# A change to a kernel

A Trainium2 kernel in Tile. Each change is traced through the code before it is run; then its result is given, and at the end why.

## The inputs

From the reference program:

~~~python
D_MODEL = 1024
BATCH = 1
SEQ = 512
DEPTH = 1
GLA_HEADS = 4
GLA_DK = 128
GLA_DV = 256
GLA_GATE_RANK = 16
GLA_GATE_NORM = 16.0
GLA_CHUNK = 64
SWA_HEADS = 16
SWA_KV_HEADS = 4
SWA_HEAD_DIM = 64
SWA_WINDOW = 128
SWA_BLOCK = 128
ROPE_THETA = 500000.0
ROPE_DIM = SWA_HEAD_DIM // 4
PEER_HEADS = 8
PEER_NKEYS = 128
PEER_EXPERTS = PEER_NKEYS * PEER_NKEYS
PEER_QDIM = 256
PEER_TOPK = 16
PEER_TOKEN_BLOCK = 128
NORM_EPS = 1e-6
GLA_KW = GLA_HEADS * GLA_DK
GLA_VW = GLA_HEADS * GLA_DV
SWA_QW = SWA_HEADS * SWA_HEAD_DIM
SWA_KVW = SWA_KV_HEADS * SWA_HEAD_DIM
IN_SPLITS = (GLA_KW, GLA_KW, GLA_VW, GLA_VW, GLA_GATE_RANK, SWA_QW, SWA_KVW, SWA_KVW, D_MODEL, D_MODEL)
IN_WIDTH = sum(IN_SPLITS)
IN_SPLIT_POINTS = tuple(int(v) for v in np.cumsum(IN_SPLITS)[:-1])
kernel_name = 'hybrid_gla_swa_sink_peer'
_drawn_inputs = setup_inputs
def setup_inputs(seed: int = 0) -> dict:
    key = jax.random.key(seed)
    ks = jax.random.split(key, 17)
    f32 = jnp.float32
    nrm = lambda k, shape, scale: jax.random.normal(k, shape, f32) * scale
    return {
        'x': nrm(ks[0], (BATCH, SEQ, D_MODEL), 1.0),
        'norm_mix_g': 1.0 + nrm(ks[1], (DEPTH, D_MODEL), 0.02),
        'w_in': nrm(ks[2], (DEPTH, D_MODEL, IN_WIDTH), D_MODEL ** -0.5),
        'w_gk2': nrm(ks[3], (DEPTH, GLA_GATE_RANK, GLA_KW), GLA_GATE_RANK ** -0.5),
        'b_gk': nrm(ks[4], (DEPTH, GLA_KW), 0.1),
        'gla_norm_g': 1.0 + nrm(ks[5], (DEPTH, GLA_DV), 0.02),
        'q_norm_g': 1.0 + nrm(ks[6], (DEPTH, SWA_HEAD_DIM), 0.02),
        'k_norm_g': 1.0 + nrm(ks[7], (DEPTH, SWA_HEAD_DIM), 0.02),
        'attn_sinks': nrm(ks[8], (DEPTH, SWA_HEADS), 0.1),
        'w_branch_a': nrm(ks[9], (DEPTH, GLA_VW, D_MODEL), GLA_VW ** -0.5),
        'w_branch_b': nrm(ks[10], (DEPTH, SWA_QW, D_MODEL), SWA_QW ** -0.5),
        'w_out': nrm(ks[11], (DEPTH, D_MODEL, D_MODEL), D_MODEL ** -0.5),
        'norm_ffn_g': 1.0 + nrm(ks[12], (DEPTH, D_MODEL), 0.02),
        'w_peer_q': nrm(ks[13], (DEPTH, D_MODEL, PEER_HEADS * PEER_QDIM), D_MODEL ** -0.5),
        'peer_sub_keys': nrm(ks[14], (DEPTH, PEER_HEADS, 2, PEER_NKEYS, PEER_QDIM // 2), (PEER_QDIM // 2) ** -0.5),
        'peer_u': nrm(ks[15], (DEPTH, PEER_EXPERTS, D_MODEL), D_MODEL ** -0.5),
        'peer_v': nrm(ks[16], (DEPTH, PEER_EXPERTS, D_MODEL), D_MODEL ** -0.5),
    }
def setup_inputs(seed=0):
    import zlib
    import numpy as np
    out = dict(_drawn_inputs(seed))
    spreads = {}
    factors = {'norm_mix_g': 3.965,
     'b_gk': 4.169,
     'gla_norm_g': 8.0,
     'q_norm_g': 8.0,
     'k_norm_g': 8.0,
     'attn_sinks': 8.0,
     'norm_ffn_g': 8.0,
     'w_peer_q': 3.943,
     'peer_sub_keys': 3.952,
     'peer_u': 4.374,
     'peer_v': 3.92}
    for name, (base, spread) in spreads.items():
        noise = np.random.default_rng([zlib.crc32(name.encode()), seed]).standard_normal(out[name].shape)
        drawn = base * np.exp(spread * noise) if base else spread * noise
        out[name] = __import__('jax').numpy.asarray(drawn.astype(out[name].dtype))
    for name, factor in factors.items():
        out[name] = (out[name] * factor).astype(out[name].dtype)
    return out
~~~

## The kernel

This version passes the check below. Parts that the changes do not touch are left out, as marked.

~~~python
from contextlib import ExitStack
import numpy as np
import concourse.bass as bass
import concourse.tile as tile
from concourse import mybir
from concourse._compat import with_exitstack
F32 = mybir.dt.float32
F32R = mybir.dt.float32r
BF = mybir.dt.bfloat16
I32 = mybir.dt.int32
U32 = mybir.dt.uint32
AF = mybir.ActivationFunctionType
OP = mybir.AluOpType
AX = mybir.AxisListType
PSUM = bass.MemoryType.PSUM
DRAM = bass.MemoryType.DRAM
D = 1024
T = 512
NT = 4
KB = 8
EPS = 1e-6
NEG = -1e30
SM = dict(gmix=(0, 8), gffn=(8, 16), glag=(16, 18), bgk=(18, 22), qg=(22, 86), kg=(86, 150),
          sink=(150, 166), cos=(166, 198), sin=(198, 230))
NSM = 230
WB = (2, 3)
NGA = 5
NXU = 3
RS = (4, 7, 8, 10, 11, 11, 12, 12, 13, 13, 14, 14, 15, 15, 16, 16, 17, 17, 18, 18, 19, 19, 20, 20, 21, 21, 22, 22)
POOLLO = 8
DS = (1, 3, 5, 7, 9, 11, 13, 16)
LO = ((0, 2, 16, 0), (2, 2, 8, 32), (4, 4, 4, 48), (8, 8, 1, 64))
GH = [[f"gk{h}", f"gq{h}", f"gv{h}", f"gv{h}"] for h in range(4)]
UNITS = (["skv"] * 4 + ["glr"] + ["sq"] * 8 + ["gr"] * 8 + ["gb"] * 8
# ... lines 35 to 51 stand in the diff
XP_ = XG * XR
TG = 128 + XG
TB = 128 - XG
TD = T - TG
CT = 32
NCK = TD // CT
# ... lines 58 to 64 stand in the diff
    nc = tc.nc
    ctx.enter_context(tc.manual_schedule())
    P = ctx.enter_context(tc.tile_pool(name="keep", bufs=1, side="left"))
    PS = ctx.enter_context(tc.tile_pool(name="psum", bufs=1, space=PSUM))
    sF = ctx.enter_context(ExitStack())
    F = sF.enter_context(tc.tile_pool(name="front", bufs=1, side="right"))
    xt = F.tile([128, KB, T], F32, name="xt", tag="gr")
    sm = P.tile([128, NSM], F32, name="sm")
    nc.sync.dma_start(sm, smalls)
    def S(n):
        return sm[:, SM[n][0]:SM[n][1]]
    ones = F.tile([128, 128], F32, name="ones")
    nc.vector.memset(ones, 1.0)
    eps = P.tile([128, 1], F32, name="eps")
    nc.vector.memset(eps, EPS)
    jp = F.tile([128, 128], I32, name="jp")
    nc.gpsimd.iota(jp, pattern=[[1, 128]], base=0, channel_multiplier=-1)
    ident = P.tile([128, 128], F32, name="ident")
    nc.vector.tensor_scalar(ident, jp, 0.0, None, op0=OP.is_equal)
    DR = ctx.enter_context(tc.tile_pool(name="scratch", bufs=1, space=DRAM))
    g3 = DR.tile([NB // 4 * 128 * 512, 1], F32, name="g3")
    zero = F.tile([128, 128], F32, name="zero")
    nc.gpsimd.memset(zero, 0.0)
    zq = [0]
    def zero_fill():
        if zq[0] < 16:
            nc.sync.dma_start(g3.rearrange("(n p a b) c -> n p a (b c)", n=16, p=128, b=128)[zq[0]],
                              zero[:, None, :].to_broadcast([128, 8, 128]))
            zq[0] += 1
    class Stream:
        def __init__(self, nraw, nsp, ahead):
            self.src, self.raw, self.hi, self.sp = [], {}, {}, {}
            self.nraw, self.nsp, self.ahead = nraw, nsp, ahead
            self.nd = self.nh = self.ns = 0
            self.lo_eng = lambda u: nc.gpsimd
            self.defer, self.goal, self.more = False, 0, 0
        def tile(self, tag, dt, u, n):
            k = u - len(UNITS)
            if k >= 0 and k % (n + 1) == n:
                return Dn.tile([128, 1024], dt, name=f"{tag}{u}", tag=tag + "x", bufs=1)
            return P.tile([128, 1024], dt, name=f"{tag}{u}", tag=tag, bufs=n)
        def dmas(self, n):
            while self.nd < min(n, len(self.src)):
                r = self.tile("raw", F32, self.nd, self.nraw)
                nc.sync.dma_start(r, self.src[self.nd])
                self.raw[self.nd] = r
                self.nd += 1
        def his(self, n):
            while self.nh < min(n, len(self.src)):
                u = self.nh
                self.dmas(u + 1)
                hi = self.tile("whi", F32R, u, self.nsp)
                nc.scalar.copy(hi, self.raw[u])
                self.hi[u] = hi
                self.nh += 1
        def splits(self, n):
            while self.ns < min(n, len(self.src)):
                u = self.ns
                self.his(u + 1)
                r, hi = self.raw.pop(u), self.hi.pop(u)
                lo = P.tile([128, 1024], F32R, name=f"wlo{u}", tag="wlo", bufs=self.nsp)
                self.lo_eng(u).tensor_tensor(lo, r, hi.bitcast(F32), OP.subtract)
                self.sp[u] = (hi, lo)
                self.ns += 1
        def get(self, u):
# ... lines 130 to 135 left out
            return self.sp.pop(u)
    st = Stream(3, 3, 2)
    for i in range(len(UNITS)):
        st.src.append(wst[i])
    if uT is not None:
        for kind, b in DENSE:
            st.src.append(uT[b] if kind == "U" else vv[b])
# ... lines 143 to 156 left out
    def split(hi_ap, lo_ap, src, lo_eng=None, hi_eng=None):
        (hi_eng or nc.scalar.copy)(hi_ap, src)
        (lo_eng or nc.gpsimd).tensor_tensor(lo_ap, src, hi_ap.bitcast(F32), OP.subtract)
    def proj(w, act, n=T, c0=0, bank=None, each=None):
        whi, wlo = w
        ahi, alo = act
        ps = bank if bank is not None else mbank()
        whi = whi.rearrange("p (k c) -> p k c", k=KB)
        wlo = wlo.rearrange("p (k c) -> p k c", k=KB)
        for kb in range(KB):
            for i, (a, b) in enumerate(((whi, ahi), (whi, alo), (wlo, ahi))):
                nc.tensor.matmul(ps[:, :n], a[:, kb, :], b[:, kb, c0:c0 + n],
# ... lines 169 to 171 left out
        return ps
# ... lines 173 to 187 left out
    def newton(r, src, sc, m):
        nc.vector.tensor_scalar(m, src, sc, EPS, OP.mult, OP.add)
# ... lines 190 to 210 left out
    def x_norm():
        for kb in range(KB):
# ... lines 213 to 216 left out
            elif kb > 1:
# ... lines 218 to 231 left out
    H = (hhi, hlo)
# ... lines 233 to 284 left out
    def transpose_to(dst, srcs, tag):
# ... lines 286 to 288 left out
        nc.scalar.copy(dst, p[:, :len(srcs) * 128].rearrange("p (a b) -> p a b", b=128))
# ... lines 290 to 335 left out
    def fillers():
        while fill:
            fill.pop(0)()
        st.splits(st.goal)
        st.dmas(st.goal + st.nraw - st.ahead)
    def swa():
        st_ = {}
        def a(i):
# ... lines 344 to 357 left out
            if t:
                nc.scalar.copy(m, spv[:, :, 128:])
# ... lines 360 to 391 left out
        def c(i):
            t, kvb, hf = i // 4, (i // 2) % 2, i % 2
            pc, pp = st_.pop(i)
# ... lines 395 to 422 left out
    def step(n=1):
        for _ in range(n):
            while side:
# ... lines 426 to 428 left out
                except StopIteration:
                    side.pop(0)
# ... lines 431 to 434 left out
    def tick():
        wait[0] -= 1
        while wait[0] <= 0 and side:
            try:
                wait[0] += next(side[0]) or 4
            except StopIteration:
                side.pop(0)
        wait[0] = max(wait[0], 0)
    side.append(x_norm())
# ... lines 444 to 448 left out
    banks = [mbank() for _ in range(NT)]
# ... lines 450 to 455 left out
    side.append(k_prep())
    w = unit("glr")
    ps = proj(w, H, each=tick)
    glr = W.tile([16, T], F32, name="glr")
    nc.scalar.copy(glr, ps[0:16, :])
# ... lines 461 to 479 left out
    side.append(decay())
    for c in range(2):
        banks = [mbank() for _ in range(NT)]
# ... lines 483 to 487 left out
        side.append(q_prep(c))
    gr = F.tile([128, KB, T], F32, name="gr", tag="gr")
    NR = 3
    late, fill = [], []
    def gr_act(d):
        fill.append(lambda: nc.scalar.activation(gb[:, d], gr[:, d], AF.Tanh, scale=0.5))
        late.append(d)
    def gr_late():
        while fill:
            fill.pop(0)()
        while late:
            d = late.pop(0)
            nc.vector.scalar_tensor_tensor(gr[:, d], gb[:, d], 1.0, gr[:, d], OP.add, OP.mult)
    for d in range(8):
        w = unit("gr")
        if d == NR:
            flush()
            gb = F.tile([128, KB, T], F32, name="gb", tag="gb")
            side.append(swa())
            nm[0] = 3
            st.defer = True
        ps = proj(w, H, each=tick)
        nc.vector.tensor_tensor(gr[:, d], ps, rb, OP.mult)
# ... lines 511 to 515 left out
    for d in range(8):
# ... lines 517 to 519 left out
        ps = proj(w, H, each=tick)
        gr_late()
        nc.vector.tensor_tensor(gb[:, d], ps, rb, OP.mult)
        (fill.append if st.defer else lambda f: f())(lambda d=d: nc.scalar.activation(gb[:, d], gb[:, d], AF.Tanh, scale=0.5))
    flush()
    nm[0] = 4
    while fill:
        fill.pop(0)()
# ... lines 528 to 532 left out
    for i in range(2):
        a_ = G.tile([128, NT, 128], F32, name=f"am{i}")
        nc.gpsimd.memset(a_, 0.0)
        am.append(a_)
    qk, vh = {}, {}
    def rr_step(n=1):
        for _ in range(n):
            if side:
                g = side.pop(0)
                try:
                    next(g)
                    side.append(g)
# ... lines 545 to 553 left out
    def gla_units(h):
        for n in ("gk", "gq"):
            w = unit(f"{n}{h}")
            ps = proj(w, H)
            t_ = G.tile([128, T], F32, name=f"{n}{h}", tag=n, bufs=2)
            nc.vector.tensor_tensor(t_, ps, rb, OP.mult)
            qk[n, h] = t_
            yield
        banks = [mbank()[:, :256] for _ in range(NT)]
# ... lines 563 to 572 left out
    def gla(h):
# ... lines 574 to 593 left out
        nc.scalar.copy(dd, c8(e3)[:, :, 63])
# ... lines 595 to 611 left out
        nc.scalar.copy(A[0:64, :, 64:128], a[0:64, 1, :, 0:64])
# ... lines 613 to 621 left out
        nc.scalar.copy(ke, kp)
# ... lines 623 to 627 left out
        for t in range(3):
            n = G.tile([128, 256], F32, name="state", tag="state", bufs=3)
            if t == 0:
                nc.scalar.copy(n, s[:, 0])
            else:
                nc.vector.scalar_tensor_tensor(n, stt[t], dt[:, t:t + 1], s[:, t], OP.mult, OP.add)
            stt.append(n)
        yield
        for eb in range(2):
# ... lines 637 to 643 left out
            nc.scalar.copy(oT[:, 2 * h + eb], o)
            yield
        sqs = []
        for eb in range(2):
            s_ = G.tile([128, T], F32, name="gsq", tag="gt", bufs=3)
            nc.scalar.activation(s_, oT[:, 2 * h + eb], AF.Square)
            sqs.append(s_)
# ... lines 651 to 663 left out
    def wb_units(ds):
        for d in ds:
            w = unit("wb")
            ps = proj(w, (obh, obl), each=mid())
            nc.vector.scalar_tensor_tensor(gb[:, d], gb[:, d], 1.0, ps, OP.add, OP.mult)
            yield
    for _ in gla_units(0):
        pass
    side.append(gla(0))
    for _ in gla_units(1):
        rr_step(1)
    for _ in wb_units(range(0, WB[0])):
        rr_step(1)
    side.append(gla(1))
    for _ in gla_units(2):
        rr_step(1)
    for _ in wb_units(range(WB[0], WB[1])):
        rr_step(1)
    side.append(gla(2))
    for _ in gla_units(3):
        rr_step(1)
    side.append(gla(3))
    for _ in wb_units(range(WB[1], 8)):
# ... lines 687 to 689 left out
    def ga_unit(d):
        w = unit("ga")
        ps = proj(w, H, each=mid())
        gas[d] = gat[:, d] if d < 4 else gr[:, d - 4]
        nc.vector.tensor_tensor(gas[d], ps, rb, OP.mult)
# ... lines 695 to 697 left out
    oal = F.tile([128, KB, T], F32R, name="oal", tag="obl")
    def oa_split(d):
        nc.vector.scalar_tensor_tensor(oT[:, d], gr[:, d], 0.5, oT[:, d], OP.mult, OP.mult)
        split(oah[:, d], oal[:, d], oT[:, d], lo_eng=(nc.vector if d % 2 else nc.gpsimd))
    for d in range(NGA):
        ga_unit(d)
        rr_step(1)
        if d < 3:
            oa_split(2 * d)
            oa_split(2 * d + 1)
    flush()
    oa_split(6)
    oa_split(7)
    for d in range(NGA):
        ga_act(d)
    sG.close()
    sM = ctx.enter_context(ExitStack())
    M = sM.enter_context(tc.tile_pool(name="merge", bufs=1, side="right"))
    mh = P.tile([128, KB, T], F32R, name="mh", tag="hhi")
    ml = P.tile([128, KB, T], F32R, name="ml", tag="hlo")
    mrs = {}
    def wa_unit(d):
        w = unit("wa")
        ps = proj(w, (oah, oal))
        r = M.tile([128, T], F32, name="mr", tag="mr", bufs=8)
        nc.vector.scalar_tensor_tensor(r, gas.pop(d), 1.0, ps, OP.add, OP.mult)
        nc.vector.tensor_tensor(r, r, gb[:, d], OP.add)
        mrs[d] = r
    for d in range(8):
        wa_unit(d)
        if d + NGA < 8:
            ga_unit(d + NGA)
            ga_act(d + NGA)
        if d == 6:
            for e in range(7):
                split(mh[:, e], ml[:, e], mrs[e], lo_eng=(nc.vector if e % 2 else nc.gpsimd))
    split(mh[:, 7], ml[:, 7], mrs[7], lo_eng=nc.vector)
    x2 = F.tile([128, KB, T], F32, name="xt2", tag="gr")
    nc.sync.dma_start(x2, xT)
    sM.close()
    bt4 = F.tile([128, 4, T], F32, name="bt4", tag="Bt")
    x1 = F.tile([128, KB, T], F32, name="x1T", tag="A16")
    XP = ctx.enter_context(tc.tile_pool(name="xtok", bufs=1, side="left"))
    ssq = PS.tile([128, 512], F32, name="ssq2", tag="S2")
    xtok = XP.tile([128, D], F32, name="xtok")
    xtk2 = XP.tile([128, D], F32, name="xtk2", tag="xtk2")
    x2d = DR.tile([XP_, D], F32, name="x2d")
    x1s = DR.tile([128, NT, D], F32, name="x1s")
    x1t = F.tile([128, NT, D], F32, name="x1t", tag="gb")
    sR = ctx.enter_context(ExitStack())
# ... lines 748 to 756 stand in the diff
    def x1_tail(d):
        if d >= 6:
            nc.tensor.matmul(ssq, ones, sqs.pop(d), start=(d == 6), stop=(d == 7))
        p = PS.tile([128, NT, 128], F32, name="tp", tag="PT" if d % 2 else "O")
        for t in range(NT):
            nc.tensor.transpose(p[:, t], x1[:, d, t * 128:(t + 1) * 128], ident)
        return p
    for d in range(9):
        if d < 8:
            w = unit("wo")
            ps = proj(w, (mh, ml))
            nc.vector.scalar_tensor_tensor(x1[:, d], ps, 0.5, x2[:, d], OP.mult, OP.add)
            s = bt4[:, d % 4]
            nc.scalar.activation(s, x1[:, d], AF.Square)
            g = S("gffn")[:, d:d + 1]
            nc.scalar.activation(xuh[:, d], x1[:, d], AF.Copy, scale=g)
            nc.vector.scalar_tensor_tensor(xul[:, d], x1[:, d], g, xuh[:, d].bitcast(F32), OP.mult, OP.subtract)
            if 0 < d < 7:
                nc.vector.tensor_tensor(s, s, sqs.pop(d - 1), OP.add)
            sqs[d] = s
        if d:
            p = x1_tail(d - 1)
            if d < 8:
                nc.scalar.copy(x1t[:, :, (d - 1) * 128:d * 128], p)
    xh = P.tile([128, KB, T], F32R, name="xh", tag="hhi")
    xl = P.tile([128, KB, T], F32R, name="xl", tag="hlo")
    tables(LNEXP)
    rb = F.tile([128, T], F32, name="rb2", tag="rb")
    nc.scalar.activation(rb, ssq, AF.Ln, bias=eps, scale=1.0 / D)
    nc.scalar.activation(rb, rb, AF.Exp, scale=-0.5)
    newton(rb, ssq, 1.0 / D, xtok[:, T:])
    nc.scalar.copy(x1t[:, :, 7 * 128:], p)
    nc.sync.dma_start(x1s, x1t)
    xn0 = F.tile([128, KB, 256], F32, name="xn0", tag="gr")
    XN, XU = (xh, xl), (xuh, xul)
    misc = XP.tile([128, 512], F32, name="misc")
    qpt = [xtk2[:, 0:T], xtk2[:, T:], misc[:, 0:T]]
    hr, qps = {}, {}
    def xn_hi(kb):
        h = bt4[:, kb % 4]
        nc.vector.scalar_tensor_tensor(h, x1[:, kb], S("gffn")[:, kb:kb + 1], rb, OP.mult, OP.mult)
        nc.scalar.copy(xh[:, kb], h)
        hr[kb] = h
    def xn_lo(kb):
        eng = nc.vector if kb in (1, 3, 6) else nc.gpsimd
        eng.tensor_tensor(xl[:, kb], hr[kb], xh[:, kb].bitcast(F32), OP.subtract)
        h = hr.pop(kb)
        nc.scalar.copy(xn0[:, kb, 0:128], h[:, 0:128])
        nc.scalar.copy(xn0[:, kb, 128:128 + XP_].rearrange("p (r t) -> p r t", t=XG),
                       h[:, None, 128:TG].to_broadcast([128, XR, XG]))
    def xtok_fill(dst, c, n, hf):
        p = PS.tile([128, 512], F32, name="tp", tag="PT" if hf else "O")
        for i in range(4):
            nc.tensor.transpose(p[0:n, i * 128:(i + 1) * 128], xn0[:, hf * 4 + i, c:c + n], ident)
        nc.scalar.copy(dst[0:n, hf * 512:(hf + 1) * 512], p[0:n, :])
    vt, it, w1, w2 = slot(name="vals"), slot(U32, "idx"), slot(name="w1"), slot(name="w2")
    vals, idx = [[x[:, i * 512:(i + 1) * 512].rearrange("p (t h k) -> p t h k", t=NT, h=8) for i in range(2)] for x in (vt, it)]
    s2t = [w1[:, i * 128:(i + 1) * 128] for i in range(4)]
    cdt = [x[:, 512:800].rearrange("p (t c) -> p t c", t=NT) for x in (w1, w2)]
    c2t = [(w1, w2)[i // 2][:, 800 + i % 2 * 72:872 + i % 2 * 72] for i in range(4)]
    posu = w2[:, 0:512].bitcast(U32).rearrange("p (t h k) -> p t h k", t=NT, h=8)
    def top16(jobs):
        for v, ix, src, tmp in jobs:
            nc.vector.max(v[:, 0:8], src)
        for v, ix, src, tmp in jobs:
            nc.vector.max_index(ix[:, 0:8], v[:, 0:8], src)
        for v, ix, src, tmp in jobs:
            nc.vector.match_replace(tmp, v[:, 0:8], src, NEG)
        for v, ix, src, tmp in jobs:
            nc.vector.max(v[:, 8:16], tmp)
        for v, ix, src, tmp in jobs:
            nc.vector.max_index(ix[:, 8:16], v[:, 8:16], tmp)
    def scores(hp):
# ... lines 830 to 836 stand in the diff
            h = hp // 2
            cd = cdt[h % 2]
            for a0, na, nb, o in ((0, 2, 16, 0), (2, 2, 8, 32), (4, 4, 4, 48), (8, 8, 1, 64)):
                (nc.vector if h == 7 else nc.gpsimd).tensor_tensor(
                    cd[:, :, o:o + na * nb].rearrange("p t (a b) -> p t a b", b=nb),
                    va[:, :, hh - 1, a0:a0 + na, None].to_broadcast([128, NT, na, nb]),
                    va[:, :, hh, None, 0:nb].to_broadcast([128, NT, na, nb]), OP.add)
    def cands(h):
        top16([(best[:, t, h], posu[:, t, h], cdt[h % 2][:, t], c2t[t]) for t in range(NT)])
    for hp in range(17):
        if hp < 16:
            w = unit("wpq")
            ps = proj(w, XU if hp < NXU else XN)
            if hp == 0:
                xn_hi(0)
            if hp < NXU:
                nc.vector.tensor_tensor(qpt[hp], ps, rb, OP.mult)
            else:
                nc.scalar.copy(qpt[hp % 2], ps)
            qps[hp] = qpt[hp if hp < NXU else hp % 2]
            if hp == 0:
                for kb in range(1, KB):
                    xn_hi(kb)
                    xn_lo(kb - 1)
                xn_lo(KB - 1)
        if hp:
            scores(hp - 1)
        if hp % 2 and hp >= 3:
            cands((hp - 3) // 2)
        if hp == NXU - 1:
            for hf in range(4):
                xtok_fill((xtok, xtk2)[hf // 2], hf // 2 * 128, (128, XP_)[hf // 2], hf % 2)
            nc.sync.dma_start(x2d, xtk2[0:XP_, :])
            sF.close()
            Dn = ctx.enter_context(tc.tile_pool(name="dense", bufs=1, side="right"))
            R = sR.enter_context(tc.tile_pool(name="route", bufs=1, side="left"))
            gate = R.tile([128, NT, 8, 16], F32, name="gate")
            best = gate
            idf = R.tile([128, NT, 2, 16, 8], BF, name="idf")
            idd = R.tile([128, NT, 16, 8], BF, name="idd")
            iof = R.tile([128, 128], F32, name="iof")
# ... lines 878 to 883 stand in the diff
            for c_, steps in ((c16, ((0, 16, 1, 0),)), (clo, LO)):
                for a0, na, st_, b0 in steps:
                    nc.gpsimd.iota(c_[:, a0:a0 + na], pattern=[[st_, na], [0, 8]], base=b0, channel_multiplier=0,
# ... lines 887 to 893 stand in the diff
    def tree(dst, m):
        for n in (1, 2, 4):
            nc.vector.tensor_tensor(m[:, 0::2 * n], m[:, 0::2 * n], m[:, n::2 * n], OP.add)
            if n < 4:
                yield
        nc.vector.tensor_tensor(dst, m[:, 0], m[:, 8], OP.add)
    pb = R.tile([128, 2, NT, 128], BF, name="pb")
    pbf = pb.rearrange("p s t x -> p s (t x)")
    def kh(v):
        return v.rearrange("p (t k h) -> p t k h", t=NT, h=8)
    def positions():
        pf = posu.rearrange("p t h k -> p (t h k)")
        sl = [slot(dt, "pt_") for dt in (F32, F32, U32)]
        i3, i1, q, q2, m = sl[0][:, 0:512], sl[0][:, 512:], sl[1][:, 0:512], sl[1][:, 512:], sl[2][:, 0:512]
        nc.vector.tensor_scalar(i3, pf, 64.0, 0.75, OP.is_ge, OP.mult)
        nc.vector.tensor_scalar(i1, pf, 32.0, None, OP.is_ge)
        nc.vector.scalar_tensor_tensor(q, pf, 48.0, i3, OP.is_ge, OP.add)
        yield
        nc.vector.scalar_tensor_tensor(q2, q, 0.5, i1, OP.mult, OP.add)
        nc.vector.tensor_scalar(m, q2, -8.0, 15.0, OP.mult, OP.add)
        nc.vector.tensor_tensor(m, m, pf, OP.bitwise_and)
        nc.vector.tensor_copy(kh(pbf[:, 1]), m.rearrange("p (t h k) -> p t k h", t=NT, h=8))
    def eq_mult(t, sd):
        eq = R.tile([128, 16, 128], BF, name="eq", tag="eq", bufs=1)
        e4 = eq.rearrange("p a (k h) -> p a k h", h=8)
        pk = pb[:, sd, t].rearrange("p (k h) -> p k h", h=8)
        nc.vector.tensor_tensor(e4, pk[:, None].to_broadcast([128, 16, 16, 8]),
                                (c16 if sd else clo)[:, :, None, :].to_broadcast([128, 16, 16, 8]),
                                OP.is_equal if sd else OP.is_ge)
        ix = idf[:, t, 1] if sd else idd[:, t]
        nc.vector.tensor_tensor(e4, e4, ix[:, :, None, :].to_broadcast([128, 16, 16, 8]), OP.mult)
        return eq
    def decode(t):
        ij = R.tile([128, 2, 128], F32, name="ij", tag="ij", bufs=2)
        for sd in range(2):
            eq = eq_mult(t, sd)
            yield
            yield from tree(ij[:, sd], eq)
        gf = gate[:, t].rearrange("p h k -> p k h")
        if t == 0:
            nc.vector.scalar_tensor_tensor(eidx, ij[:, 0], 128.0, ij[:, 1], OP.mult, OP.add)
            nc.vector.tensor_copy(wgt.rearrange("p (k h) -> p k h", h=8), gf)
            return
        if t == 3:
            nc.vector.tensor_copy(w3.rearrange("p (k h) -> p k h", h=8), gf)
            place(ij)
            return
        gk = R.tile([128, 128], F32, name="gkh", tag="gkh")
        nc.vector.tensor_copy(gk.rearrange("p (k h) -> p k h", h=8), gf)
        if t == 1:
# ... lines 944 to 954 left out
        nc.scalar.copy(ijg, p)
# ... lines 956 to 959 left out
    scs, heads = [], [[] for _ in range(8)]
# ... lines 961 to 976 left out
    def scatter(h, k):
# ... lines 978 to 984 left out
        heads[h].append(i)
# ... lines 986 to 995 left out
    def xfer(us):
        dma[0] += us / DUTY
    def onehot(n):
        t, t0 = divmod(TG + 4 * n, 128)
        ijg = ijgs[t]
        o = slot(F32, "oh").rearrange("p (s k x) -> p s k x", s=2, k=4)
# ... lines 1002 to 1007 left out
    def gmm(n):
        c, q = divmod(n, CQ)
        if gout:
            gout.pop(0)()
        if q == 0:
            gbs[c] = Dn.tile([128, 128, CT], F32, name="gbuild", tag="gbuf", bufs=2)
        o = hot.pop(n)
# ... lines 1015 to 1017 left out
        nc.scalar.copy(gbs[c].rearrange("p i t -> p t i")[:, q * 4:q * 4 + 4, :], p)
        if q == CQ - 1:
            g = gbs.pop(c).rearrange("p (q i) t -> p q (i t)", i=4)
            def put(x):
                nc.sync.dma_start(gd[x:x + 4, :, c].rearrange("q j x -> j q x"), g[:, x:x + 4])
                xfer(0.9)
            gout.extend([lambda x=x: put(x) for x in range(0, 32, 4)])
    def route():
        b32 = gate.rearrange("p t h k -> p (t h) k")
        for i in range(2):
            for sd in range(2):
                nc.scalar.copy(idf[:, :, sd, :, 4 * i:4 * i + 4], idx[i][:, :, sd::2, :].rearrange("p t h a -> p t a h"))
        nc.scalar.copy(idd[:, :, 0], idf[:, :, 0, 0])
# ... lines 1031 to 1073 left out
        for i in range(AHEAD):
# ... lines 1075 to 1078 left out
        for i in range(NGR):
# ... lines 1080 to 1086 left out
            if i + AHEAD < NGR:
                onehot(i + AHEAD)
# ... lines 1089 to 1092 left out
        while gout:
            gout.pop(0)()
    late, early, used, acc2 = [False], [0], [-1], []
    turn, nxt, born = [0], [], {}
# ... lines 1097 to 1101 left out
    def gather():
        slots = [("v", s_) for s_ in range(128)] + [("y", s_) for s_ in range(XS)]
        n_ = len(slots)
        use = {"v": (128, hd, wgt, eidx), "y": (XP_, hd2, wgt2, eid2)}
        xs_ = {"v": xtok}
# ... lines 1107 to 1109 left out
        def issue(k):
            nonlocal grp, n
            while n < min(n_, k + (3 if late[0] else 2)):
                for i in range(min(2 if late[0] else 1, n_ - n)):
                    if late[0]:
                        if i == 0:
                            grp = Dn.tile([128, 2, 2 * D], F32, name="rows", tag="gbuf", bufs=2)
                        rows[n] = grp[:, i]
                    else:
                        rows[n] = R.tile([128, 2 * D], F32, name="row", tag="er", bufs=2)
                        early[0] = n + 1
                    born[n] = turn[0]
                    m, ix = use[slots[n][0]][0::3]
                    nc.gpsimd.indirect_dma_start(
                        out=rows[n][0:m, :], out_offset=None, in_=uv_rows,
                        in_offset=bass.IndirectOffsetOnAxis(ap=ix[0:m, slots[n][1]:slots[n][1] + 1], axis=0))
                    n += 1
                    pool[0] += 1.27
                    xfer(2.54)
        issue(0)
        nxt[:] = [0]
        yield
        for k in range(n_ + 1):
            if k:
                kind, s_ = slots[k - 1]
                m, h_, w_, _ = use[kind]
                cur = rows.pop(k - 1)[0:m, D:]
                if kind == "y" and s_ == 0:
                    acc["y"] = Lt.tile([128, D], F32, name="accy")
                    nc.vector.tensor_scalar(acc["y"][0:m, :], cur, h_[0:m, 0:1], None, op0=OP.mult)
                else:
                    a_ = acc[kind][0:m, :]
                    nc.vector.scalar_tensor_tensor(a_, cur, h_[0:m, s_:s_ + 1], a_, OP.mult, OP.add)
                if kind == "v" and s_ == 127:
                    nc.sync.dma_start(out[0:128, :], acc["v"])
                dve[0] += 1.31
                if k == early[0]:
                    early[0] = 0
                issue(k)
                nxt[:] = [k] if k < n_ else []
                yield
            if k == 112:
                xs_["y"] = Lt.tile([128, D], F32, name="xtk3")
                nc.sync.dma_start(xs_["y"][0:XP_, :], x2d)
            if k < n_:
                kind, s_ = slots[k]
                m, h_, w_, _ = use[kind]
                cur, hc = rows[k][0:m, 0:D], h_[0:m, s_:s_ + 1]
                nc.vector.scalar_tensor_tensor(cur, cur, 1.0, xs_[kind][0:m, :], OP.mult, OP.mult, accum_out=hc)
                nc.scalar.activation(hc, hc, AF.Gelu)
                nc.scalar.activation(hc, hc, AF.Copy, scale=w_[0:m, s_:s_ + 1])
                dve[0] += 1.22
                used[0] = k
                nxt.clear()
                yield
        acc2.append(acc["y"])
    ring, gts, wrs, ws, accs = {}, {}, {}, {}, {}
    later = []
    def get(kind, b):
        assert DENSE[pos[0] - base] == (kind, b)
# ... lines 1170 to 1200 stand in the diff
        i = nc.sync.dma_start(g[:, NCK - NSC:], g3.rearrange("(q p x) c -> q p (x c)", p=128, x=512)[q]).ins
        if q == 0:
            assert not scs
# ... lines 1204 to 1225 stand in the diff
        cs = slice(c * 128, (c + 1) * 128)
        for i, (v_, a) in enumerate(((vh_, hi), (vh_, lo), (vl_, hi))):
            nc.tensor.matmul(accs[c][:, 0:TD], v_[:, cs], a, start=(first and i == 0), stop=(last and i == 2))
    def v_step(b, first, last):
        w = get("V", b)
        for c in range(8) if first else range(7, -1, -1):
            v_mm(c, b, w, first, last)
        ws.pop(b)
        pe[0] += 24 * (TD / 2400 + 0.014)
    base = len(UNITS)
    def lo_eng(u):
        if u - base < POOLLO:
            return nc.gpsimd
        dve[0] += 1.142
        return nc.vector
    st.lo_eng, st.more = lo_eng, 1
    r_ = route()
    per = NGR / (N0 - LEAD - TAIL - 3) / KB
    due = [0.0]
    def feed():
        due[0] += per
        while due[0] >= 1:
            due[0] -= 1
            next(r_, None)
    def pump():
        for x in (dve, dma, pool):
            x[0] = max(x[0], pe[0] - SLACK)
# ... lines 1253 to 1259 stand in the diff
                if used[0] > u:
                    break
    def sum_phase(ph):
# ... lines 1263 to 1273 stand in the diff
            a = accs[c][:, 0:TD]
            later.append(lambda c=c, a=a: add(c, a) if ph else nc.scalar.copy(yT[:, c], a))
    def finish(c):
        z = yT[:, c]
        nc.vector.tensor_tensor(z, z, accs[c][:, 0:TD], OP.add)
        def tr():
            p = PS.tile([128, 4, 128], F32, name="yt", tag=BANKS[c])
            cs = slice(c * 128, (c + 1) * 128)
            for t in range(1, NT):
                n = TB if t == 1 else 128
                a = 128 * t - TG + 128 - n
                nc.tensor.transpose(p[0:n, t], z[:, a:a + n], ident)
            nc.vector.tensor_tensor(xr[0:TB, 1, cs], xr[0:TB, 1, cs], p[0:TB, 1], OP.add)
            nc.vector.tensor_tensor(xr[:, 2:4, cs], xr[:, 2:4, cs], p[:, 2:4], OP.add)
            if c % 4 == 0:
                ch = slice(c * 128, (c + 4) * 128)
                for t in range(1, NT):
                    n = TB if t == 1 else 128
                    nc.sync.dma_start(out[(t + 1) * 128 - n:(t + 1) * 128, ch], xr[0:n, t, ch])
        return tr
    BANKS = ("S2", "S2", "PT", "O", "M2", "M3", "M0", "M1")
# ... lines 1295 to 1304 stand in the diff
            for _ in range(RS.count(b)):
                next(r_)
            if b == RS[-1]:
                side.append(gather())
            if b == N0 - TAIL - 4:
                for _ in r_:
                    pass
                late[0] = True
            if b == N0 - TAIL - 1:
                while early[0]:
                    step()
                sR.close()
                Lt = ctx.enter_context(tc.tile_pool(name="late", bufs=1, side="right"))
                yT = Lt.tile([128, 8, TD], F32, name="yT")
            if b == N0 - GL:
                g_load(0)
                g_load(1)
            pool[0] = max(pool[0], pe[0] - SLACK)
            k = round(len(scs) / max(N0 - GL - 1 - b, 1) + (b % 2 - 0.5) / 2)
            for x in scs[:k]:
                scatter(*x)
            del scs[:k]
            if b >= RS[-1]:
                pump()
        while later:
            later.pop(0)()
        big = PS.tile([128, 2, 512], F32, name="oacc", tag="S2")
# ... lines 1332 to 1348 stand in the diff
                flush()
                xr = Dn.tile([128, 4, D], F32, name="xr", tag="gbuf", bufs=2)
                nc.sync.dma_start(xr[0:TB, 1], x1s[XG:, 1])
                nc.sync.dma_start(xr[0:XG, 0], x1s[0:XG, 1])
                nc.sync.dma_start(xr[:, 2:4], x1s[:, 2:4])
        if not end:
            sum_phase(ph)
    wl_ = [get("V", NB - 2), get("V", NB - 1)]
    trs = []
    for c in range(7, -1, -1):
        for i in range(2):
            v_mm(c, NB - 2 + i, wl_[i], False, i == 1)
        trs.append(finish(c))
        if len(trs) > 2:
            trs.pop(0)()
        if c == 3:
            for hf in range(2):
                ch = slice(hf * 512, (hf + 1) * 512)
                ps = PS.tile([128, 512], F32, name="xo", tag=f"M{1 - hf}")
                nc.tensor.matmul(ps[0:XG, :], sel[0:XP_, :], acc2[0][0:XP_, ch], start=True, stop=True)
                nc.vector.tensor_tensor(xr[0:XG, 0, ch], xr[0:XG, 0, ch], ps[0:XG, :], OP.add)
            nc.sync.dma_start(out[128:TG, :], xr[0:XG, 0])
    for f in trs:
        f()
def layout(inputs):
    f = np.float32
    A = {k: np.asarray(v) for k, v in inputs.items()}
    x = A["x"][0]
    win = A["w_in"][0]
    o = np.cumsum([0, 512, 512, 1024, 1024, 16, 1024, 256, 256, 1024, 1024])
    gq, gk, gv, gr, _, sq, sk, sv, ga, gb = [win[:, o[j]:o[j + 1]] for j in range(10)]
    heads = []
    for b in range(8):
        h = 8 * (b // 4) + b % 4
        heads += [h, h + 4]
    cols = np.concatenate([np.arange(h * 64, h * 64 + 64) for h in heads])
    sq = sq[:, cols]
    def ws(w):
        n = w.shape[1] // 128
        return w.reshape(8, 128, n, 128).transpose(2, 1, 0, 3).reshape(n, 128, 1024)
    def tm(w, kk):
        n = w.shape[1]
        return w.reshape(8 // kk, kk, 128, n).transpose(0, 2, 1, 3).reshape(8 // kk, 128, kk * n)
    parts = {"gr": ws(gr), "gb": ws(gb), "ga": ws(ga), "wa": ws(A["w_branch_a"][0]), "wb": ws(A["w_branch_b"][0][cols]),
             "wo": ws(A["w_out"][0]), "wpq": ws(A["w_peer_q"][0]), "glr": ws(win[:, o[4]:o[4] + 128]),
             "sq": np.concatenate([tm(sq[:, :512], 2), tm(sq[:, 512:], 2)]),
             "skv": tm(np.concatenate([sk, sv], 1), 2)}
    for h in range(4):
        parts[f"gk{h}"] = ws(gk[:, h * 128:h * 128 + 128])
        parts[f"gq{h}"] = ws(gq[:, h * 128:h * 128 + 128])
        parts[f"gv{h}"] = tm(gv[:, h * 256:h * 256 + 256], 4)
    n, wst = {}, []
    for u in UNITS:
        wst.append(parts[u][n.get(u, 0)])
# ... lines 1403 to 1414 left out
    return {
# ... lines 1416 to 1419 left out
        "keysT": C(A["peer_sub_keys"][0].reshape(16, 128, 128).transpose(2, 0, 1)),
# ... lines 1421 to 1424 left out
def kernel(**inputs):
# ... lines 1426 to 1429 left out
    for name, a in layout(inputs).items():
        arrays[f"in_{name}_dram"] = a
        args.append(nc.dram_tensor(f"in_{name}_dram", a.shape, mybir.dt.from_np(a.dtype), kind="ExternalInput").ap())
    args.append(nc.dram_tensor("out_0_dram", (T, D), F32, kind="ExternalOutput").ap())
# ... lines 1434 to 1437 left out
~~~

## The check

Each version is built for the chip and then run in the instruction-level simulator with its race detector on. The run must end, and the outputs must be finite and agree with the reference within bounds. A version can fail by a data race, a semaphore race, a deadlock, NaN or inf, wrong values, a read of memory that it has not written, or a refusal by the build. The simulator fills memory that was never written with NaN and refuses most reads of bytes that still belong to an earlier tile. Tile gives a tile its slot at its first write; tiles of one tag take their slots in the order in which the code first writes them, while other ready work may be reordered; a deadlock over slots is found when the kernel is built. The race detector takes semaphore waits and drains, with what follows from them, as order. Queue order serves between TensorE's matmuls and transposes, except in the row-tile case below; on another engine it does not order a compute instruction's write after an earlier compute instruction's read, whatever the distance. It also counts as data races, when nothing orders them, two engines on one PSUM bank and 32-partition quadrant, reads included; two matmuls from different row tiles of one tiling mode into one bank and quadrant; and two Pool instructions in which different Q7 cores both read or both write the same 16 partitions, the cores being counted from each operand's start partition. A wait on an engine's compute instruction covers its earlier compute instructions. Most reads of SBUF or PSUM bytes last written under another tensor's name are refused, padding included.

## Change 1, to the kernel above

~~~diff
--- before.py
+++ after.py
@@ -35,17 +35,15 @@
          + GH[0] + GH[1] + ["wb"] * WB[0] + GH[2] + ["wb"] * (WB[1] - WB[0]) + GH[3] + ["wb"] * (8 - WB[1])
          + ["ga"] * NGA + ["wa", "ga"] * (8 - NGA) + ["wa"] * NGA + ["wo"] * 8 + ["wpq"] * 16)
 NB = 128
-N0 = 102
-NRING = 17
-NHR = 9
-NOO = 6
-AHEAD = 5
+N0 = 92
+NRP = 11
+NOO = 4
+AHEAD = 3
 LEAD = 23
 TAIL = 3
 SLACK = 3.0
 DUTY = 0.97
 GL = 3
-WA = 3
 XG = 32
 XR = 128 // XG
 XS = -(-128 // XR)
@@ -58,7 +56,7 @@
 NSC = 128 // CT
 NGR = (TD - 128) // 4
 CQ = CT // 4
-PHASES = [(0, N0)] + [(b, min(b + NRING + NHR, NB)) for b in range(N0, NB, NRING + NHR)]
+PHASES = [(0, N0), (N0, N0 + 20), (N0 + 20, NB)]
 DENSE = [(kind, b) for lo, hi in PHASES for kind in "UV" for b in range(lo, hi)]
 @with_exitstack
 def tile_block(ctx, tc, xT, wst, smalls, wgk2, keysT, uT, vv, uv_rows, out):
@@ -748,9 +746,9 @@
     RA = sR.enter_context(tc.tile_pool(name="work", bufs=1, side="left"))
     def slot(dt=F32, name="oo", n=1024):
         return RA.tile([128, n], dt, name=name, tag="oo", bufs=NOO)
-    ky = [slot(name="ky").rearrange("p (a b) -> p a b", b=128) for _ in range(2)]
-    for i in range(2):
-        nc.sync.dma_start(ky[i], keysT[:, 8 * i:8 * i + 8])
+    ky = {i: xtok[:, i * 128:(i + 1) * 128] for i in range(NXU - 1)}
+    for i in ky:
+        nc.sync.dma_start(ky[i], keysT[:, i])
     sqs = {}
     xuh = F.tile([128, KB, T], F32R, name="xuh", tag="obh")
     xul = F.tile([128, KB, T], F32R, name="xul", tag="obl")
@@ -830,7 +828,7 @@
         qp = qps.pop(hp)
         sc = PS.tile([128, NT, 128], F32, name="sc", tag="PT" if hp % 2 else "O")
         for t in range(NT):
-            nc.tensor.matmul(sc[:, t], qp[:, t * 128:(t + 1) * 128], ky[hp // 8][:, hp % 8, :], start=True, stop=True)
+            nc.tensor.matmul(sc[:, t], qp[:, t * 128:(t + 1) * 128], ky[hp], start=True, stop=True)
         va, ix, hh = vals[hp // 8], idx[hp // 8], hp % 8
         top16([(va[:, t, hh], ix[:, t, hh], sc[:, t], s2t[t]) for t in range(NT)])
         if hp % 2:
@@ -878,6 +876,9 @@
             nc.gpsimd.iota(iof, pattern=[[1, 128]], base=0, channel_multiplier=0, allow_small_or_imprecise_dtypes=True)
             qb = Dn.tile([128, 4096], F32, name="qb", tag="gbuf", bufs=2)
             qpt = [qb[:, i * T:(i + 1) * T] for i in range(2)]
+            kys = qb[:, 2 * T:2 * T + 2048].rearrange("p (a b) -> p a b", b=128)
+            nc.sync.dma_start(kys[:, NXU - 1:], keysT[:, NXU - 1:])
+            ky.update({i: kys[:, i] for i in range(NXU - 1, 16)})
         if hp == 9:
             c16 = R.tile([128, 16, 8], BF, name="c16")
             clo = R.tile([128, 16, 8], BF, name="clo")
@@ -887,7 +888,7 @@
                                    allow_small_or_imprecise_dtypes=True)
     cands(7)
     gd = DR.tile([NB // 4, 128, NCK - NSC, 4 * CT], F32, name="gd")
-    hs = DR.tile([N0 - NRING, 128, TD], F32, name="hs")
+    hs = DR.tile([N0 // 2 - NRP, 128, 2 * TD], F32, name="hs")
     eidx, eid2 = [misc[:, a:b].bitcast(I32) for a, b in ((0, 128), (384, 384 + XS))]
     wgt, hd, wgt2, hd2 = [misc[:, a:b] for a, b in ((128, 256), (256, 384), (384 + XS, 384 + 2 * XS),
                                                     (384 + 2 * XS, 384 + 3 * XS))]
@@ -1170,31 +1171,30 @@
         pos[0] += 1
         xfer(1.27)
         return st.get(pos[0] - 1)
-    def spilled(b):
-        return NRING <= b < N0
     def h_step(b, each=None):
         w = get("U", b)
         bank = PS.tile([128, 512], F32, name="hp", tag=f"M{b % 2}")
         ps = proj(w, XN, n=TD, c0=TG, bank=bank, each=each)
-        if spilled(b):
-            g = Dn.tile([128, TD], F32, name="hw", tag="hw", bufs=3)
-        elif b < N0 or (b - N0) % (NRING + NHR) < NRING:
-            g = ring[b] = Dn.tile([128, TD], F32, name="ring", tag="ring", bufs=NRING)
-        else:
-            g = ring[b] = Lt.tile([128, TD], F32, name="hr", tag="hr", bufs=NHR)
-        nc.scalar.activation(g, ps[:, :TD], AF.Gelu)
+        p = b // 2
+        spill = NRP <= p < N0 // 2
+        if b % 2 == 0:
+            if spill:
+                ring[p] = Dn.tile([128, 2, TD], F32, name="hw", tag="hw", bufs=2)
+            else:
+                ring[p] = Dn.tile([128, 2, TD], F32, name="ring", tag="ring", bufs=NRP)
+        nc.scalar.activation(ring[p][:, b % 2], ps[:, :TD], AF.Gelu)
         pe[0] += 24 * (TD / 2400 + 0.014)
-        if spilled(b):
-            nc.scalar.dma_start(hs[b - NRING], g)
-            xfer(0.5)
+        if spill and b % 2:
+            nc.scalar.dma_start(hs[p - NRP], ring.pop(p).rearrange("p i t -> p (i t)"))
+            xfer(0.9)
         for f in later[:2]:
             f()
         del later[:2]
-    def h_load(b):
-        if spilled(b):
-            ring[b] = Lt.tile([128, TD], F32, name="hr", tag="hr", bufs=NHR)
-            nc.sync.dma_start(ring[b], hs[b - NRING])
-            xfer(0.5)
+    def h_load(p):
+        if NRP <= p < N0 // 2:
+            ring[p] = Dn.tile([128, 2, TD], F32, name="ring", tag="ring", bufs=NRP)
+            nc.sync.dma_start(ring[p].rearrange("p i t -> p (i t)"), hs[p - NRP])
+            xfer(0.9)
     def g_load(q):
         g = Lt.tile([128, NCK, 4 * CT], F32, name="gt", tag="gt", bufs=2)
         nc.sync.dma_start(g[:, 0:NCK - NSC], gd[q])
@@ -1204,22 +1204,22 @@
             after(i, 7)
         xfer(1.8)
         gts[q] = g
-    def w_a(b):
-        if b % 4 == 1 and 4 < b and b // 4 + 1 < NB // 4:
-            g_load(b // 4 + 1)
-        g = gts[b // 4].rearrange("p c (i t) -> p c i t", t=CT)[:, :, b % 4, :]
-        wr = Lt.tile([128, TD], F32, name="wr", tag="wr", bufs=3)
-        nc.vector.tensor_tensor(wr.rearrange("p (c t) -> p c t", t=CT),
-                                ring.pop(b).rearrange("p (c t) -> p c t", t=CT), g, OP.mult)
-        dve[0] += (2 * TD + 200) / 960
-        hi = Lt.tile([128, TD], F32R, name="wh", tag="wh", bufs=5)
+    def w_a(p):
+        c0 = p % 2 * 2
+        g = gts[p // 2].rearrange("p c (i t) -> p i c t", t=CT)[:, c0:c0 + 2]
+        wr = Lt.tile([128, 2, TD], F32, name="wr", tag="wr", bufs=2)
+        nc.vector.tensor_tensor(wr.rearrange("p i (c t) -> p i c t", t=CT),
+                                ring.pop(p).rearrange("p i (c t) -> p i c t", t=CT), g, OP.mult)
+        dve[0] += (4 * TD + 300) / 960
+        hi = Lt.tile([128, 2, TD], F32R, name="wh", tag="wh", bufs=3)
         nc.scalar.copy(hi, wr)
-        wrs[b] = (wr, hi)
-    def w_b(b):
-        wr, hi = wrs.pop(b)
-        lo = Lt.tile([128, TD], F32R, name="wl", tag="wl", bufs=4)
+        wrs[p] = (wr, hi)
+    def w_b(p):
+        wr, hi = wrs.pop(p)
+        lo = Lt.tile([128, 2, TD], F32R, name="wl", tag="wl", bufs=2)
         nc.vector.tensor_tensor(lo, wr, hi.bitcast(F32), OP.subtract)
-        ws[b] = (hi, lo)
+        for i in range(2):
+            ws[2 * p + i] = (hi[:, i], lo[:, i])
     def v_mm(c, b, w, first, last):
         vh_, vl_ = w
         hi, lo = ws[b]
@@ -1253,7 +1253,7 @@
         turn[0] += 1
         for _ in range(2):
             if side and max(dve[0], dma[0], pool[0]) < pe[0] + SLACK:
-                if nxt and not late[0] and turn[0] < born[nxt[0]] + 2:
+                if nxt and not late[0] and turn[0] < born[nxt[0]] + 3:
                     break
                 u = used[0]
                 step()
@@ -1263,11 +1263,12 @@
         def add(c, src):
             nc.vector.tensor_tensor(yT[:, c], yT[:, c], src, OP.add)
             dve[0] += 0.47
+        if ph:
+            ev = Lt.tile([128, 2, TD], F32, name="ev", tag="wr", bufs=2)
         for c in (7, 6):
             if ph:
-                t = Lt.tile([128, TD], F32, name="ev", tag="wr", bufs=3)
-                nc.scalar.copy(t, accs[c][:, 0:TD])
-                later.append(lambda c=c, t=t: add(c, t))
+                nc.scalar.copy(ev[:, 7 - c], accs[c][:, 0:TD])
+                later.append(lambda c=c: add(c, ev[:, 7 - c]))
             else:
                 nc.scalar.copy(yT[:, c], accs[c][:, 0:TD])
         for c in range(5, -1, -1):
@@ -1295,10 +1296,9 @@
     for ph, (b0, b1) in enumerate(PHASES):
         for b in range(b0, b1):
             if b == b1 - 1:
-                for v in range(b0, b0 + WA):
-                    w_a(v)
-                for v in range(b0, b0 + WA - 1):
-                    w_b(v)
+                w_a(b0 // 2)
+                w_b(b0 // 2)
+                w_a(b0 // 2 + 1)
             h_step(b, feed if LEAD <= b < N0 - TAIL - 3 else None)
             if b == RS[0]:
                 dve[0] = 27.0
@@ -1332,17 +1332,17 @@
         for c, tg in enumerate(BANKS):
             accs[c] = big[:, c] if c < 2 else PS.tile([128, 512], F32, name="oa", tag=tg)
         end = b1 == NB
-        if not ph:
-            for b in range(NRING, NHR - 1):
-                h_load(b)
         for b in range(b0, b1 - 2 if end else b1):
-            if not ph:
-                h_load(b + NHR - 1)
-            if b + WA < b1:
-                w_a(b + WA)
+            p = b // 2
+            if not ph and b % 2 == 0 and p:
+                h_load(p - 1 + NRP)
+            if b % 4 == 1 and b // 4 + 2 < NB // 4:
+                g_load(b // 4 + 2)
+            if b % 2 and p + 2 < b1 // 2:
+                w_a(p + 2)
             pump()
-            if b + WA - 1 < b1:
-                w_b(b + WA - 1)
+            if b % 2 == 0 and p + 1 < b1 // 2:
+                w_b(p + 1)
             v_step(b, b == b0, b == b1 - 1)
             pump()
             if b == NB - 6:
~~~

### Trace

1. The hunks, in order.
 - Constants: N0 102→92, NRP=11 pairs, NOO 6→4, AHEAD 5→3; NRING, NHR and WA removed.
 - PHASES becomes (0,92), (92,112), (112,128).
 - `ky`: keys 0 and 1 go into `xtok[:, 0:256]`, the rest later into `qb`; `scores` indexes `ky[hp]`.
 - `hs` becomes [35,128,704].
 - `h_step`/`h_load`: pair tiles, tags "ring" (11) and "hw" (2).
 - `w_a`/`w_b`: pair tiles, tags wr 2, wh 3, wl 2.
 - `pump`: born+2→3. `sum_phase`: one `ev` pair tile under tag wr.
 - Main loops: new prologue, `g_load` moved, new `h_load` timing.

2. Keys. `keysT` is [128,16,128], so `keysT[:, i]` is [128,128], matching `xtok[:, i*128:(i+1)*128]`. Does another user of `xtok` overwrite keys 0 and 1 before `scores(0)` and `scores(1)`? `newton(..., xtok[:, T:])` touches columns 512 up only. `xtok_fill` runs at hp==2 after `scores(hp - 1)`, which is scores(1), and Tile puts the write after that read. Closed by the position of `if hp == NXU - 1`.

3. Keys 2 to 15. `kys = qb[:, 1024:3072]`, 2048 columns, viewed [128,16,128]; the DMA fills rows 2..15. `qpt` takes columns 0..1023, so nothing overlaps. First reader is scores(2) at hp=3, traced after the load, with `qp` in `misc`; scores(15) at hp=16 is last. Rows 0 and 1 of `kys` are never written and `ky.update` starts at 2, so they are never read. `qb` was held until scores(15) before as well, through `qpt`; the second gbuf slot is there for the first `gbuild`.

4. Tag "oo" with four slots: vt, it, w1, w2 fill it. `positions` takes three more while `posu` in w2 is read. Is that a cycle? vt (vals) is last read by the sums of scores(15); it (idx) by the `idf` copies printed at the head of `route`; w1 by `cands(7)`. Three slots free with w2 held: enough. After `positions` all four serve the one-hots: three ahead, then `onehot(i + 3)`, so at most four live, one over AHEAD as with 5 and 6. Lines 1031 to 1073 are left out, and whether one takes a slot cannot be settled.

5. Space. TD=352, so a pair is 2816 B. Dn: ring 23936→30976 and hw 4224→5632, +8448. RA: 24576→16384, −8192. Net +256 B while `sR` is open. Visible sum then: keep 71104 (streams 36864, hhi/hlo 32768, smalls), xtok pool 10240, RA 16384, R about 31232, Dn 77568 (gbuf 32768, x tags 8192), giving 206528 against about 212992. Late: the old visible sum is 71104+10240+69120+60288 = 210752, which fitted. New Lt is yT 11264, gt 11264, wr 5632, wh 8448, wl 5632, accy and xtk3 8192 = 50432; total 209344, lower. The early peak sits 4224 B under the old late one before hidden R tiles such as `ijg`. The total is incomplete; no overflow is shown.

6. Spill. Phase 0: pairs 0..10 in ring, 11..45 through hw. b=22 allocates hw and writes half 0; b=23 writes half 1, then `dma_start(hs[0], ...)` and pop. The last, b=91, writes `hs[34]`, the final row. The third hw tile waits for a DMA issued earlier on the same queue, so no cycle.

7. Reload. At b=2 (p=1) `h_load(11)` takes pair 0's slot, whose reader `w_a(0)` was traced at b=91. At p=35 comes `h_load(45)`; from p=36 the guard stops it. `w_a(11)` runs at b=19 (p=9), the load at b=2. Phase 1's pair 46 takes the slot of pair 35, read long before. Phases 1 and 2 hold 10 and 8 pairs, within 11.

8. wr/wh/wl. b=91: w_a(0), w_b(0), w_a(1). b=0: w_b(1). b=1: w_a(2) takes wr slot 0, freed by w_b(0), and the third wh. b=2: w_b(2) takes wl slot 0, freed by v_step(1). b=3: w_a(3) takes the first wh, again freed by v_step(1). Does any tile wait on a later reader? No; each reader is already traced. End: w_a(63) at b=123, w_b(63) at b=124, so ws[126] and ws[127] exist for the tail.

9. gt, two slots. g_load(0) and g_load(1) at b=89, after `Lt` opens at b=88. b=1: g_load(2) needs the readers of gt 0, w_a(0) and w_a(1), already traced; w_a(4) uses it at b=5. b=5: g_load(3), after w_a(2) and w_a(3). b=85: g_load(23), used by w_a(46) at b=111. b=117: g_load(31); b=121 gives 32 and stops. `assert not scs`: at b=88 the divisor is max(0,1)=1 and round(len−0.25)=len, so the list is empty; `r_` was drained at b=85.

10. Pair index in `w_a`: `g` is "p i c t" sliced by c0 = 0 or 2, [128,2,11,32]; ring and wr match. Three free dims suit a tensor_tensor, by the "three 3-D patterns" that the Trainium skill mentions in its section on scalar operands on DVE. Block 4q+i maps to pair 2q+i//2, consistent.

11. The middle phase. `sum_phase(1)` writes ev[:,0] from c=7 and ev[:,1] from c=6 at once, freeing M1 and M0 for `h_step`. The tag's earlier wr tiles were read by w_b(54) and w_b(55). Eight adds drain in four h_steps, before w_a(56) at b=127 wants a slot. Adding into yT, copied in phase 0, gives the right sum; each phase restarts its accumulation with `first`.

12. Matmul operands hi[:, i] and lo[:, i] are [128,352], under 512 columns. DENSE follows the new PHASES, and `get` asserts the order.

13. No fault surfaced. The riskiest new access is the pair reload into "ring" slots, closed by `w_a(0)` and `w_a(1)` preceding `h_load(11)`. What remains is the unformed space total and hidden slot users. The forecast is a pass.

Verdict before the run: it passes the check (chance of passing: 80 in 100).

### Result

The version passed the check. It also gave the right result on a Trainium2 chip.

## Why change 1 passed

A near version deadlocked:

~~~text
DeadlockException: Deadlock detected!
Tile w1_4289 (needed by I-4408, InstMatchReplace from kernel.py::822) is waiting for a slot of tag 'oo' of pool 'work' (bufs=4); all of that tag's slots are held by idx_4288, ky_3931, ky_3932, vals_4287.
Tile tp_4481 (needed by I-4482, InstMatmult from kernel.py::808) is waiting for a slot of tag 'O' of pool 'psum' (bufs=1); all of that tag's slots are held by sc_4395.
If the tiles on a line above must be live at the same time, raise bufs= for their tag or give some of them another tag.
  line 1431, in kernel: with tile.TileContext(nc) as tc:
~~~

From that version to this one:

~~~diff
--- before.py
+++ after.py
@@ -747,7 +747,7 @@
     def slot(dt=F32, name="oo", n=1024):
         return RA.tile([128, n], dt, name=name, tag="oo", bufs=NOO)
-    ky = [slot(name="ky").rearrange("p (a b) -> p a b", b=128) for _ in range(2)]
-    for i in range(2):
-        nc.sync.dma_start(ky[i], keysT[:, 8 * i:8 * i + 8])
+    ky = {i: xtok[:, i * 128:(i + 1) * 128] for i in range(NXU - 1)}
+    for i in ky:
+        nc.sync.dma_start(ky[i], keysT[:, i])
     sqs = {}
     xuh = F.tile([128, KB, T], F32R, name="xuh", tag="obh")
@@ -829,5 +829,5 @@
         sc = PS.tile([128, NT, 128], F32, name="sc", tag="PT" if hp % 2 else "O")
         for t in range(NT):
-            nc.tensor.matmul(sc[:, t], qp[:, t * 128:(t + 1) * 128], ky[hp // 8][:, hp % 8, :], start=True, stop=True)
+            nc.tensor.matmul(sc[:, t], qp[:, t * 128:(t + 1) * 128], ky[hp], start=True, stop=True)
         va, ix, hh = vals[hp // 8], idx[hp // 8], hp % 8
         top16([(va[:, t, hh], ix[:, t, hh], sc[:, t], s2t[t]) for t in range(NT)])
@@ -877,4 +877,7 @@
             qb = Dn.tile([128, 4096], F32, name="qb", tag="gbuf", bufs=2)
             qpt = [qb[:, i * T:(i + 1) * T] for i in range(2)]
+            kys = qb[:, 2 * T:2 * T + 2048].rearrange("p (a b) -> p a b", b=128)
+            nc.sync.dma_start(kys[:, NXU - 1:], keysT[:, NXU - 1:])
+            ky.update({i: kys[:, i] for i in range(NXU - 1, 16)})
         if hp == 9:
             c16 = R.tile([128, 16, 8], BF, name="c16")
~~~

The tightest place is tag "oo" of pool 'work', cut to `NOO=4`. Four tiles need it together while scores run: `vt, it, w1, w2 = slot(name="vals"), slot(U32, "idx"), slot(name="w1"), slot(name="w2")`. They fit because the keys no longer call `slot`. `ky = {i: xtok[:, i * 128:(i + 1) * 128] ...}` puts keys 0 and 1 in `xtok`, and `kys` holds the other fourteen in `qb`.

The near version kept two `ky` tiles under the tag. Its message lists the holders as idx_4288, ky_3931, ky_3932, vals_4287, with w1_4289 waiting, needed by an InstMatchReplace: the `match_replace` in `top16`, whose `tmp` is `s2t`, part of w1. The first key tile is read until `scores(7)` and the second until `scores(15)`, both after that first `match_replace`, so neither can be released. tp_4481 waits behind sc_4395 on tag 'O', likely the first score tile, whose `match_replace` cannot run.

The kernel before the change had `NOO = 6`, room for two key tiles and these four.

The rule, from the message: a tag must give at least as many slots as it has tiles live at the same time, or some of them need another home. `xtok_fill` overwrites keys 0 and 1 only after `scores(1)` is traced.

The trace in hindsight. Step 4 decided it: "four slots: vt, it, w1, w2 fill it"; step 2 and step 3 settle the keys' new homes. The sums recount: 206528, 210752 and 209344 bytes, 35 spilled pairs, `h_load(45)` at p=35. Step 4 rested on left-out lines for other slot users in `route`, and step 5 on a visible total only; the pass settles both doubts for the build. Step 13 named the ring reload as riskiest, while the near version broke at the "oo" tag that step 4 had counted.

To carry over. When a change lowers a tag's bufs, list every tile of that tag live at the first instruction needing the last of them, with each one's last read. Tiles moved out need a home whose later writes follow those reads.
